# A change to a kernel

A Trainium2 kernel in raw Bass. Each change is traced through the code before it is run; then its result is given, and at the end why.

## The inputs

From the reference program:

~~~python
D_MODEL = 1024
BATCH = 1
SEQ = 256
DEPTH = 2
CHUNK = 64
Q_BLOCK = 128
FOX_HEADS = 4
FOX_HEAD_DIM = 64
SB_HEADS = 4
SB_HEAD_DIM = 64
GDN_HEADS = 4
GDN_KEY_DIM = 128
GDN_VAL_DIM = 128
CONV_WIDTH = 4
FOX_W = FOX_HEADS * FOX_HEAD_DIM
SB_W = SB_HEADS * SB_HEAD_DIM
GDN_KW = GDN_HEADS * GDN_KEY_DIM
GDN_VW = GDN_HEADS * GDN_VAL_DIM
MIX_W = FOX_W + SB_W + GDN_VW
N_BRANCH = 3
FFN_HIDDEN = 2816
N_SUBLAYERS = 3
IN_SIZES = (FOX_W, FOX_W, FOX_W, FOX_HEADS,
            SB_W, SB_W, SB_W,
            2 * GDN_KW + GDN_VW, GDN_HEADS, GDN_HEADS,
            GDN_VW,
            N_BRANCH * D_MODEL)
IN_COLS = sum(IN_SIZES)
DEEPNORM_ALPHA = (2.0 * DEPTH) ** 0.25
DEEPNORM_BETA = (8.0 * DEPTH) ** -0.25
LN_EPS = 1e-5
RMS_EPS = 1e-6
kernel_name = 'hybrid_fox_sb_gdn_macaron_deepnorm'
_drawn_inputs = setup_inputs
def setup_inputs(seed: int = 0) -> dict:
    key = jax.random.key(seed)
    ks = jax.random.split(key, 20)
    f32 = jnp.float32
    def nrm(k, shape, s):
        return jax.random.normal(k, shape, f32) * s
    x = nrm(ks[0], (BATCH, SEQ, D_MODEL), 1.0)
    c = nrm(ks[1], (BATCH, D_MODEL), 1.0)
    w_ada = nrm(ks[2], (DEPTH, D_MODEL, N_SUBLAYERS * 3 * D_MODEL), 0.2 * D_MODEL ** -0.5)
    b_ada = nrm(ks[3], (DEPTH, N_SUBLAYERS * 3 * D_MODEL), 0.02)
    ln_g = 1.0 + nrm(ks[4], (DEPTH, N_SUBLAYERS, D_MODEL), 0.02)
    ln_b = nrm(ks[5], (DEPTH, N_SUBLAYERS, D_MODEL), 0.02)
    ffn_w_up = nrm(ks[6], (DEPTH, 2, D_MODEL, 2 * FFN_HIDDEN), D_MODEL ** -0.5)
    ffn_w_down = nrm(ks[7], (DEPTH, 2, FFN_HIDDEN, D_MODEL), DEEPNORM_BETA * FFN_HIDDEN ** -0.5)
    w_in = nrm(ks[8], (DEPTH, D_MODEL, IN_COLS), D_MODEL ** -0.5)
    b_forget = jax.random.uniform(ks[9], (DEPTH, FOX_HEADS), f32, 1.0, 5.0)
    conv_w = nrm(ks[10], (DEPTH, CONV_WIDTH, 2 * GDN_KW + GDN_VW), CONV_WIDTH ** -0.5)
    gdn_a_log = jnp.log(jax.random.uniform(ks[11], (DEPTH, GDN_HEADS), f32, 1.0, 16.0))
    dt = jnp.exp(jax.random.uniform(ks[12], (DEPTH, GDN_HEADS), f32, math.log(1e-3), math.log(1e-1)))
    gdn_dt_bias = dt + jnp.log(-jnp.expm1(-dt))
    gdn_norm_g = 1.0 + nrm(ks[13], (DEPTH, GDN_VAL_DIM), 0.02)
    w_branch = jnp.concatenate([nrm(ks[14], (DEPTH, FOX_W, D_MODEL), FOX_W ** -0.5),
                                nrm(ks[15], (DEPTH, SB_W, D_MODEL), SB_W ** -0.5),
                                nrm(ks[16], (DEPTH, GDN_VW, D_MODEL), GDN_VW ** -0.5)], axis=1)
    w_o = nrm(ks[17], (DEPTH, D_MODEL, D_MODEL), DEEPNORM_BETA * D_MODEL ** -0.5)
    return {'x': x, 'c': c, 'w_ada': w_ada, 'b_ada': b_ada, 'ln_g': ln_g, 'ln_b': ln_b,
            'ffn_w_up': ffn_w_up, 'ffn_w_down': ffn_w_down, 'w_in': w_in, 'b_forget': b_forget,
            'conv_w': conv_w, 'gdn_a_log': gdn_a_log, 'gdn_dt_bias': gdn_dt_bias,
            'gdn_norm_g': gdn_norm_g, 'w_branch': w_branch, 'w_o': w_o}
def setup_inputs(seed=0):
    import zlib
    import numpy as np
    out = dict(_drawn_inputs(seed))
    spreads = {}
    factors = {'b_ada': 3.203, 'gdn_norm_g': 8.0}
    for name, (base, spread) in spreads.items():
        noise = np.random.default_rng([zlib.crc32(name.encode()), seed]).standard_normal(out[name].shape)
        drawn = base * np.exp(spread * noise) if base else spread * noise
        out[name] = __import__('jax').numpy.asarray(drawn.astype(out[name].dtype))
    for name, factor in factors.items():
        out[name] = (out[name] * factor).astype(out[name].dtype)
    return out
~~~

## The kernel

This version passes the check below. Parts that the changes do not touch are left out, as marked.

~~~python
import math
from contextlib import ExitStack
import concourse.bass as bass
from concourse import mybir
F32 = mybir.dt.float32
F32R = mybir.dt.float32r
ALU = mybir.AluOpType
ACT = mybir.ActivationFunctionType
AX = mybir.AxisListType
ds = bass.ds
P = 128
BIG = 1.0e30
LN_EPS = 1e-5
RMS_EPS = 1e-6
PER = {
# ... lines 16 to 27 left out
    "fox_s": 2, "fox_max": 2, "fox_neg": 2, "fox_rec": 2, "fox_p": 2, "sb_z": 2, "sb_abs": 1, "sb_sp": 1,
    "sb_arg": 1, "g_gu": 2, "g_em": 2, "g_a": 2, "g_mats": 2, "x_tmp": 4, "x_set": 2, "inv_x": 14,
    "ats": 10, "vnew": 3, "o_raw": 1, "o_lo": 2, "ggn": 1, "rhs1": 1,
# ... lines 31 to 42 stand in the diff
    DEPTH = w_in.shape[0]
    HID = w_down.shape[2]
    TAPS = conv_w.shape[1]
    NT = SEQ // P
    KD = D // P
    KH = HID // P
    CW = 256
    NCH = HID // CW
# ... lines 51 to 73 left out
    U_A, U_M, U_B = 0, FFN_U, FFN_U + MIX_U
    UNITS = 2 * FFN_U + MIX_U
    assert UNITS % 2 == 0
# ... lines 77 to 84 stand in the diff
        stage, i = divmod(g, ADA_N)
        return (stage, 2, i) if i < KD else (stage + 1, (i - KD) // KD, i % KD)
    LEVELS = 6
    RAW = 5
    TAIL, LATE, HEAD, SECOND = 6, 3, 4, 2
# ... lines 90 to 99 left out
    with ctx:
        def sb(name, shape, dt=F32, where=None):
            return (where or ctx).enter_context(nc.sbuf_tensor(name, shape, dt))
        with ExitStack() as landing:
            wraw = sb("wraw", [P, RAW, 2048], F32, landing)
        wlo = sb("wlo", [P, RAW, 2048], F32R)
        whi = sb("whi", [P, 4, 1024], F32R)
        aw = sb("aw", [P, 2048])
        hhi = sb("hhi", [P, KD, SEQ], F32R)
        hlo = sb("hlo", [P, KD, SEQ], F32R)
        x = sb("x", [P, NT, D])
        lnw = sb("lnw", [P, NT, D])
        acc = sb("acc", [P, 3 * D])
        gatebc = sb("gatebc", [P, D])
        ident = sb("ident", [P, P])
# ... lines 115 to 122 left out
        cols = sb("cols", [P, 192])
        sc = sb("sc", [P, KD])
        modab = sb("modab", [P, 2, KD])
# ... lines 126 to 130 left out
        mhalf = sb("mhalf", [P, 8])
        epsc = sb("epsc", [P, 1])
        prm = sb("prm", [P, 12])
# ... lines 134 to 140 stand in the diff
            sg = sb("sg", [P, NT, CW], F32, ffn_mem)
            act_t = sb("act_t", [P, NT, CW], F32, ffn_mem)
        gates = sb("gates", [P, NT, 3 * D])
# ... lines 144 to 176 left out
        dec = sb("dec", [P, HEADS])
        dtmp = sb("dtmp", [P, HEADS])
        oss = sb("oss", [P, 8])
# ... lines 180 to 185 stand in the diff
        def hi_view(n):
            return whi[:, HI_SLOT[n], :] if HI_SLOT[n] < 4 else whi2[:, HI_SLOT[n] - 4, :]
        def pre_conv(j):
# ... lines 189 to 191 left out
        pg = ctx.enter_context(nc.psum_tensor("pg", [P, 4, 512], F32))
        pt = ctx.enter_context(nc.psum_tensor("pt", [P, 4, 512], F32))
        qkt = att[:, 0:4, :].rearrange("p a (b s) -> p a b s", b=2)
        val = att[:, 4:6, :]
        ones = tri1[:, 1, :]
        tri = tri1[:, 0, :]
        merged = gates[:, :, 0:D]
        S = {name: ctx.enter_context(nc.semaphore("s_" + name)) for name in
             [*sorted(PER), *ONCE, "fills", "masks", "masks_done", "out"]}
        def counter(l):
            def at(name, k=1):
                return k if l is None else l * PER.get(name, 0) + (OFF.get(name, 0) + k)
            return at
        block = ctx.enter_context(nc.Block())
        @block.sync
        def _(sp):
# ... lines 208 to 224 stand in the diff
                    return wraw[:, slot, :].rearrange("p (k c) -> p k c", k=k)
                def slot(u):
                    return (l * UNITS + u) % RAW
                def free(u):
                    if l * UNITS + u >= RAW:
                        sp.wait_ge(S["w_used"], at("w_used", 2 * (u - RAW) + 2))
# ... lines 231 to 236 left out
                def up_unit(f, u, j, ui):
                    d = w_view(slot(u), 4)
                    src = []
                    for half in (0, 1):
                        w = w_up[l:l + 1, f, ui * 512:(ui + 1) * 512, half * HID + j * CW:half * HID + (j + 1) * CW]
# ... lines 242 to 248 stand in the diff
                    for d in range(DOWN_U):
                        rows(w_down[:, f], u0 + UP_U + d, d * 2 * P)
# ... lines 251 to 286 left out
                sp.dma_start(prm[:, 4:8], dt_bias[l:l + 1, :].broadcast_to((P, HEADS))).then_inc(S["prm_in"], 16)
                sp.dma_start(prm[:, 8:12], a_log[l:l + 1, :].broadcast_to((P, HEADS))).then_inc(S["prm_in"], 16)
                sp.dma_start(nrmg[:, :], norm_g[l:l + 1, :].broadcast_to((P, P))).then_inc(S["prm_in"], 16)
                mixer()
                ffn(1, U_B)
            for t in range(NT):
                sp.wait_ge(S["x_affine"], NT * (STAGES - 1) + t + 1)
                sp.dma_start(out[0, t * P:(t + 1) * P, :], x[:, t, :]).then_inc(S["out"], 16)
# ... lines 295 to 313 stand in the diff
            sel(tri, ALU.is_ge, 0.0, 0, [[1, P]], -1)
            sel(trid[:, :], ALU.is_ge, 0.0, 0, [[-1, P]], 1)
# ... lines 316 to 338 left out
            for b in (0, 1):
                r = slice(64 * b, 64 * b + 64)
                pool.tensor_copy(lev_t[r, :, :], lev_w[r, 0:LEVELS, r]).then_inc(S["fills"], 1)
                pool.tensor_copy(lev1[r, :], lev1_w[r, r]).then_inc(S["fills"], 1)
                pool.tensor_copy(ident2[r, :], ident[r, r]).then_inc(S["fills"], 1)
                pool.wait_ge(S["fills"], 12 + LEVELS + 3 * b)
            pool.memset(epsc[:, :], RMS_EPS).then_inc(S["masks_done"], 1)
            def ada_load(g):
                stage, c, k = ada_row(g)
                la, sa = divmod(stage, 3)
                if g >= 2:
                    pool.wait_ge(S["ada"], g - 1)
# ... lines 351 to 370 stand in the diff
                            pool.dma_start(acc[0:1, c0:c1], b_ada[la:la + 1, sa * 3 * D + c0:sa * 3 * D + c1]).then_inc(S["acc_row"], 16)
                def ln_rows(stage):
                    la, sa = divmod(stage, 3)
                    dst = last_rows if stage == STAGES - 1 else lnw
                    for n, src in enumerate((ln_g, ln_b)):
                        pool.dma_start(dst[:, n, :], src[la:la + 1, sa, :].broadcast_to((P, D))).then_inc(S["ln_rows"], 16)
# ... lines 377 to 385 left out
                def stage_loads(s):
                    stage = 3 * l + s
# ... lines 388 to 408 left out
        EV_Q = [2 * u + 4 for u in CH_U]
        Q_M1 = [39 + 2 * lv for lv in range(LEVELS)]
# ... lines 411 to 417 stand in the diff
                for quarter in (2 * half, 2 * half + 1):
                    n = 4 * (NT * k + t) + quarter + 1
                    for c in (2 * quarter, 2 * quarter + 1):
                        ins = act.activation(lnw[:, t, c * P:(c + 1) * P], pt[:, 2 * t + half, (c % 4) * P:(c % 4 + 1) * P],
                                             ACT.Identity, bias=modab[:, 1, c:c + 1], scale=modab[:, 0, c:c + 1])
                    ins.then_inc(S["h_f32"], 1)
                    act.wait_ge(S["h_f32"], at("h_f32", n))
                    act.activation(hhi[:, 2 * quarter:2 * quarter + 2, t * P:(t + 1) * P],
                                   lnw[:, t, quarter * 256:(quarter + 1) * 256].rearrange("p (k s) -> p k s", k=2),
                                   ACT.Copy).then_inc(S["h_hi"], 1)
            for l in range(DEPTH):
                at = counter(l)
                def split(h, size=1024):
                    n = 2 * UNITS * l + h
                    q, o = n // 2 % RAW, n % 2 * size
                    act.wait_ge(S[f"raw_in{q}"], 32 * (n // (2 * RAW) + 1))
                    if HI_PREV[n] >= 0:
                        act.wait_ge(S["w_used"], 4 + HI_PREV[n] + 1)
# ... lines 436 to 442 stand in the diff
                    act.wait_ge(S["act_T"], at("act_T", f * NCH + c + 1))
                    act.activation(athi[:, 2 * c:2 * c + 2, :], src, ACT.Copy).then_inc(S["act_hi"], 1)
                def gate_bc(stage, b0):
                    act.wait_ge(S["gate_mm"], stage + 1)
                    act.activation(gatebc[:, :], pt[:, b0:b0 + 2, :].rearrange("p b c -> p (b c)"), ACT.Copy).then_inc(S["gate_bc"], 1)
# ... lines 448 to 461 stand in the diff
                        split(h0 + 4 * c + 4)
                        split(h0 + 4 * c + 5)
                        act_hi(f, c - 1)
                        split(h0 + 4 * c + 6)
                    silu(f, u0, 0, NCH - 1)
                    silu(f, u0, 1, NCH - 1)
                    last = (l, s) == (DEPTH - 1, 2)
                    for h in range(4 * NCH + 3, 2 * FFN_U + (0 if last else 2)):
                        split(h0 + h)
                        if h == 4 * NCH + 5:
                            act_hi(f, NCH - 1)
                        if h == 4 * NCH + 18:
                            gate_bc(3 * l + s, 2)
                    if not last:
                        norm_stage(s, u0 + FFN_U)
# ... lines 477 to 520 left out
                def conv_first(j):
                    act.wait_ge(S["mix_ev"], at("mix_ev", CONV_CH[j] + 1))
                    act.wait_ge(S["convw"], at("convw", 1))
                    for c in range(4):
                        ins = act.activation(post_conv(j)[:, c, :], pre_conv(j)[:, c, 1:1 + SEQ], ACT.Copy,
                                             scale=convw[:, 4 * j + c:4 * j + c + 1])
                    ins.then_inc(S["conv0"], 1)
                def squares():
                    act.wait_ge(S["conv_silu"], at("conv_silu", 2))
                    src = cv[:, 0:8, :].rearrange("p c s -> p (c s)")
# ... lines 531 to 547 left out
                def log_rows():
                    act.wait_ge(S["lg"], at("lg", 4))
                    for h in range(HEADS):
                        act.activation(scr[:, h * SEQ:(h + 1) * SEQ], tri1[:, :, :].rearrange("p a s -> p (a s)"), ACT.Copy,
                                       scale=lg[:, 0, h:h + 1]).then_inc(S["lgu"], 1)
                    for h in range(HEADS):
                        act.activation(scr[:, 1024 + h * P:1024 + (h + 1) * P], tri, ACT.Copy,
                                       scale=lg[:, 1, h:h + 1]).then_inc(S["lgu"], 1)
# ... lines 556 to 611 left out
                def kv():
# ... lines 613 to 615 left out
                    for t in range(NT):
                        for h in range(HEADS):
                            ins = act.activation(vn[:, t, h, :], pt[:, 1 + t, h * P:(h + 1) * P], ACT.Copy,
                                                 scale=kb[:, t, h:h + 1])
# ... lines 620 to 642 left out
                def o_sq(t):
                    act.wait_ge(*((S["o0_mm"], at("o0_mm", 1)) if t == 0 else (S["o_raw"], at("o_raw", 1))))
                    src = pt[:, 2, :] if t == 0 else lnw[:, 1, 0:512]
# ... lines 646 to 730 left out
                ffn(0, 0, U_A, l == 0)
                mixer()
                ffn(1, 2, U_B, False)
# ... lines 734 to 744 stand in the diff
                    ins = pe.matmul(dst[32 * m:32 * m + 32, 0:2 * KD], fold[:, :], r[:, m, :], start=True, stop=True)
                ins.then_inc(S["mod_mm"], 1)
            def gate_rows(stage, b0):
                pe.wait_ge(S["ada"], ADA_N * stage + KD)
# ... lines 749 to 752 left out
            def x_transposes(t, k=None):
                for c in range(KD):
                    if k is not None and c % 4 == 0:
                        pe.wait_ge(S["ln_x"], 2 * (NT * k + t) + c // 4 + 1)
                    ins = pe.transpose(pt[:, 2 * t + c // 4, (c % 4) * P:(c % 4 + 1) * P],
# ... lines 758 to 772 stand in the diff
                    for n, (i, j) in enumerate(((0, 0), (0, 1), (1, 0))):
                        ins = pe.matmul(out_ap, a[i], b[j], start=first and n == 0, stop=last and n == 2,
                                        skip_group_check=group)
                    return ins
                def wv(h, size=512):
                    n, m = (1024 if size > 12 else 24), 2 * UNITS * l + h
                    lo = wlo[:, m // 2 % RAW, m % 2 * n:m % 2 * n + n]
                    return [w.rearrange("p (k c) -> p k c", c=size) for w in (hi_view(m)[:, 0:n], lo)]
                def h_part(kt, t):
                    return [h[:, kt, t * P:(t + 1) * P] for h in (hhi, hlo)]
# ... lines 783 to 788 left out
                def act_transposes(c):
                    for t in range(NT):
                        for k in (0, 1):
# ... lines 792 to 800 stand in the diff
                            pe.wait_ge(S["w_lo"], at("w_lo", h0 + q + 1))
                            ins = up_half(h0, 0, q, t)
                            if t == 1:
# ... lines 804 to 812 stand in the diff
                                pe.wait_ge(S["act"], at("act", up0 + 2 * (c - 1)))
                            for t in range(NT):
                                ins = up_half(h0, c, q, t)
# ... lines 816 to 821 stand in the diff
                                act_transposes(c - 1)
                    d0 = 4 * NCH
                    d1 = 2 * FFN_U
                    def down(h, t, ns=(0, 1)):
                        w = wv(h0 + h, 1024)
                        pe.wait_ge(S["w_lo"], at("w_lo", h0 + h + 1))
# ... lines 828 to 854 left out
                    for t in range(NT):
# ... lines 856 to 859 left out
                        if t == 1 and 3 * l + s < STAGES - 1:
                            pe.wait_ge(S["mod_cols"], at("mod_cols", s + 1))
                            x_transposes(0, 3 * l + s)
                        for n in (0, 1):
                            for h in range(d1 - LATE, d1):
                                ins = down(h, t, (n,))
                                if (t, n) == (1, 1):
                                    ins.then_inc(S["w_used"], 1)
# ... lines 868 to 874 stand in the diff
                    h = 2 * (U_M + CH_U[k] + ui) + half
                    b = 2 * (k % 2)
                    pe.wait_ge(S["w_lo"], at("w_lo", h + 1))
# ... lines 878 to 881 left out
                    first, last = (ui, half) == (0, 0), (ui, half) == (1, 1)
# ... lines 883 to 1184 left out
                def mixer():
# ... lines 1186 to 1206 left out
                    for t in range(NT):
# ... lines 1208 to 1219 left out
                        for n in (0, 1):
                            for q in range(q1, q2):
                                ins, = rows_half(q, t, False, q == q2 - 1, (n,))
                                if (t, n) == (1, 1):
                                    ins.then_inc(S["w_used"], 1)
# ... lines 1225 to 1227 left out
                                next_columns(3 * l + 1)
                ffn(0, 0, U_A)
                mixer()
# ... lines 1231 to 1275 stand in the diff
                                         op0=ALU.add, op1=ALU.mult).then_inc(S["mod_a"], 1)
                dve.scalar_tensor_tensor(out=modt[:, :], in0=pt[:, 0, KD:2 * KD], scalar=1.0, in1=b,
                                         op0=ALU.add, op1=ALU.mult).then_inc(S["mod_a"], 1)
                dve.wait_ge(S["mod_a"], at("mod_a", 2 * k + 2))
                dve.tensor_tensor(modab[:, 1, :], modt[:, :], pt[:, 0, 0:KD], ALU.add).then_inc(S["mod_cols"], 1)
            def h_low(at, k, t, half):
                for quarter in (2 * half, 2 * half + 1):
                    c = slice(2 * quarter, 2 * quarter + 2)
                    dve.wait_ge(S["h_hi"], at("h_hi", 4 * (NT * k + t) + quarter + 1))
                    dve.tensor_tensor(hlo[:, c, t * P:(t + 1) * P],
                                      lnw[:, t, quarter * 256:(quarter + 1) * 256].rearrange("p (k s) -> p k s", k=2),
                                      hhi[:, c, t * P:(t + 1) * P].bitcast(F32), ALU.subtract).then_inc(S["h_lo"], 1)
            for l in range(DEPTH):
                at = counter(l)
                def split(h, size=1024):
                    n = 2 * UNITS * l + h
                    a, lo = [w[:, n // 2 % RAW, n % 2 * size:n % 2 * size + size] for w in (wraw, wlo)]
                    dve.wait_ge(S["w_hi"], at("w_hi", h + 1))
                    dve.tensor_tensor(lo, a, hi_view(n)[:, 0:size].bitcast(F32), ALU.subtract).then_inc(S["w_lo"], 1)
                def act_lo(f, c):
                    src = pt[:, c % 2, :].rearrange("p (k s) -> p k s", k=2)
                    dve.wait_ge(S["act_hi"], at("act_hi", f * NCH + c + 1))
                    rows = slice(2 * c, 2 * c + 2)
                    dve.tensor_tensor(atlo[:, rows, :], src, athi[:, rows, :].bitcast(F32), ALU.subtract).then_inc(S["act_lo"], 1)
                def act_mul(f, t, c):
                    k = 2 * (f * NCH + c) + t + 1
                    dve.wait_ge(S["up_silu"], at("up_silu", k))
                    dve.tensor_tensor(act_t[:, t, :], sg[:, t, :], pg[:, 2 * (c % 2) + t, CW:2 * CW], ALU.mult).then_inc(S["act"], 1)
                def ada(g):
                    stage, c, k = ada_row(g)
                    dve.wait_ge(S[f"ada_in{g % 2}"], 16 * (g // 2 + 1))
                    if k:
                        dve.wait_ge(S["ada"], g)
                    elif g:
                        dve.wait_ge(S["acc_row"], 16 + 32 * (g // ADA_N) - (16 if stage == STAGES - 1 and c == 2 else 0))
                    a = acc[:, c * D:(c + 1) * D]
                    dve.scalar_tensor_tensor(out=a, in0=aw[:, (g % 2) * D:(g % 2 + 1) * D], scalar=sc[:, k:k + 1], in1=a,
                                             op0=ALU.mult, op1=ALU.add).then_inc(S["ada"], 1)
                def ada_range(s):
                    stage = 3 * l + s
# ... lines 1316 to 1320 left out
                def shift(stage, t, rows=lnw):
                    dve.wait_ge(S["x_gain"], NT * stage + t + 1)
                    dve.tensor_tensor(x[:, t, :], x[:, t, :], rows[:, 1, :], ALU.add).then_inc(S["x_affine"], 1)
                def affine_part(stage, n):
                    if stage >= 0:
                        (gain, shift)[n % 2](stage, n // 2)
                def ffn(f, s, u0, first):
                    h0 = 2 * u0
# ... lines 1329 to 1343 stand in the diff
                        split(h0 + 4 * c + 4)
                        if g < done:
                            ada(g)
                            g += 1
# ... lines 1348 to 1356 stand in the diff
                            column_parts(3 * l + s + 1, 0)
                    act_mul(f, 0, NCH - 1)
                    act_mul(f, 1, NCH - 1)
                    for h in range(4 * NCH + 3, 2 * FFN_U + (0 if last else 2)):
# ... lines 1361 to 1363 left out
                        if h % 2 == 0 and g < done:
                            ada(g)
                            g += 1
# ... lines 1367 to 1373 stand in the diff
                    scale = 1.0 if s == 1 else 2.0
                    def residual(t, n):
# ... lines 1376 to 1378 left out
                        else:
                            dve.wait_ge(S["w_used"], at("w_used", 2 * u_next))
                        dve.wait_ge(S["gate_bc"], 3 * l + s + 1)
# ... lines 1382 to 1618 left out
                    dve.tensor_tensor(lnw[:, 1, 0:512], gd(0, "at"), pt[:, 0, :], ALU.add).then_inc(S["o_raw"], 1)
# ... lines 1620 to 1670 left out
                def mixer():
                    pad()
                    g, done = ada_range(1)
                    for q in range(SLOTS):
                        i, half = q // 2, q % 2
# ... lines 1676 to 1745 left out
                        if q == 68:
                            merged_lo(1)
# ... lines 1748 to 1754 stand in the diff
                ffn(1, 2, U_B, False)
_INS = ["x", "c", "w_ada", "b_ada", "ln_g", "ln_b", "ffn_w_up", "ffn_w_down", "w_in", "b_forget", "conv_w",
# ... lines 1757 to 1772 left out
~~~

## The check

Each version is built for the chip and then run in the instruction-level simulator with its race detector on. The run must end, and the outputs must be finite and agree with the reference within bounds. A version can fail by a data race, a semaphore race, a deadlock, NaN or inf, wrong values, a read of memory that it has not written, or a refusal by the build. The simulator fills memory that was never written with NaN and refuses most reads of bytes that still belong to an earlier tile.

## Change 1, to the kernel above

~~~diff
--- before.py
+++ after.py
@@ -31,12 +31,12 @@
     "q_s": 1, "y_ev": 12, "o_pre": 2, "o_ms": 2, "o_pw": 2, "o_gated": 2, "merged1": 4, "merged": 4, "m_lo": 2, "x_affine": 6,
 }
 OFF = {
-    "w_used": 4, "ln_xt": 4, "mod_mm": 1, "act_lo": 2, "act": 2, "mod_a": 1,
-    "mod_cols": 1, "h_f32": 8, "h_hi": 8, "h_lo": 8,
+    "w_used": 4, "ln_xt": 4, "mod_mm": 4, "act_lo": 2, "act": 2, "mod_a": 4,
+    "mod_cols": 4, "h_f32": 8, "h_hi": 8, "h_lo": 8,
 }
-ONCE = ["fold", "col_tr", "col_red", "rows_in", "x_in", "acc_zero", "first_row", "cols_T", "cols", "sc_ready", "pro", "ada", "gate_bc", "ada_in0", "ada_in1",
-        "acc_row", "clr", "raw_in0", "raw_in1", "raw_in2", "raw_in3", "raw_in4",
-        *(f"pro_in{u}" for u in range(5))]
+ONCE = ["col_tr", "col_red", "rows_in", "x_in", "first_row", "cols_T", "cols", "sc_ready", "pro", "ada", "gate_bc", "ada_in0",
+        "ada_in1", "acc_row", "clr", "raw_in0", "raw_in1", "raw_in2", "raw_in3", "raw_in4", "early_mm",
+        *(f"pro_in{u}" for u in range(6))]
 def trunk(nc, x_in, c_in, w_ada, b_ada, ln_g, ln_b, w_up, w_down, w_in, b_forget, conv_w,
           a_log, dt_bias, norm_g, w_branch, w_o, out):
     _, SEQ, D = x_in.shape
@@ -77,8 +77,10 @@
     PAIRS = (NCH - 1) // 2
     assert 2 * PAIRS + 1 == NCH
     STAGES = 3 * DEPTH
-    PRO = 8
-    PRO_IN = [0, 0, 1, 1, 2, 2, 3, 4]
+    QUARTERS = 4
+    EARLY = 2
+    QW = D // QUARTERS
+    PRO_IN = [0, 1, 2, 2, 3, 3, 4, 5]
     ADA_N = 3 * KD
     ADA_ALL = KD + ADA_N * (STAGES - 1)
     def ada_row(g):
@@ -134,7 +136,7 @@
         nrmg = sb("nrmg", [P, P])
         sb("line_pad", [P, 16])
         with ExitStack() as first_mem:
-            pro = sb("pro", [P, 8, 2048], F32, first_mem)
+            pro = sb("pro", [P, 2 * QUARTERS, 2048], F32, first_mem)
         with ExitStack() as ffn_mem:
             athi = sb("athi", [P, KH, SEQ], F32R, ffn_mem)
             atlo = sb("atlo", [P, KH, SEQ], F32R, ffn_mem)
@@ -180,6 +182,7 @@
         ors = sb("ors", [P, 8])
         convw = sb("convw", [P, TAPS * 12])
         part_sum = sb("part_sum", [P, 2, 32])
+        bias_c = sb("bias_c", [P, 2 * KD])
         fold = sb("fold", [P, 32])
         spare = gates[:, :, :].rearrange("p t c -> p (t c)")
         sqr = spare[:, 2080:4128]
@@ -208,17 +211,27 @@
             def pair(dst, src, name):
                 for d, s in zip(dst, src):
                     sp.dma_start(d, s).then_inc(S[name], 16)
-            sp.dma_start(lnw[0:8, 0, 384:512], c_in.rearrange("b (k p) -> (b k) p", p=P)).then_inc(S["rows_in"], 16)
-            sp.dma_start(lnw[0:48, 0, 0:128], ln_g.rearrange("l s (k p) -> (l s k) p", p=P)).then_inc(S["rows_in"], 16)
-            sp.dma_start(lnw[0:48, 0, 128:256], ln_b.rearrange("l s (k p) -> (l s k) p", p=P)).then_inc(S["rows_in"], 16)
-            sp.dma_start(lnw[0:96, 0, 256:384], conv_w.rearrange("l t (c p) -> (l t c) p", p=P)).then_inc(S["rows_in"], 16)
-            for u in range(PRO):
-                k, c = u % 4, u // 4
-                sp.dma_start(pro[:, u, :].rearrange("p (k c) -> p k c", k=2),
-                             w_ada[0, 2 * k * P:(2 * k + 2) * P, c * D:(c + 1) * D].rearrange("(k p) c -> p k c", p=P)
-                             ).then_inc(S[f"pro_in{PRO_IN[u]}"], 16)
-                if u == 1:
+            sp.dma_start(gatebc[0:8, 384:512], c_in.rearrange("b (k p) -> (b k) p", p=P)).then_inc(S["rows_in"], 16)
+            sp.dma_start(gatebc[0:16, 512:640], b_ada[0:1, 0:2 * D].rearrange("a (k p) -> (a k) p", p=P)).then_inc(S["rows_in"], 16)
+            def ada_quarter(q):
+                for g in (0, 1):
+                    d = pro[:, 2 * q + g, :].rearrange("p (k n c) -> p k n c", k=4, n=2)
+                    for n in (0, 1):
+                        w = w_ada[0, g * 4 * P:(g + 1) * 4 * P, n * D + q * QW:n * D + (q + 1) * QW]
+                        sp.dma_start(d[:, :, n, :], w.rearrange("(k p) c -> p k c", p=P)).then_inc(S[f"pro_in{PRO_IN[2 * q + g]}"], 16)
+            def early_unit(q):
+                d = wraw[:, q, :].rearrange("p (k n c) -> p k n c", k=2, n=2)
+                for n in (0, 1):
+                    w = w_up[0, 0, q * QW:(q + 1) * QW, n * HID:n * HID + EARLY * CW]
+                    sp.dma_start(d[:, :, n, :], w.rearrange("(k p) c -> p k c", p=P)).then_inc(S[f"raw_in{q}"], 16)
+            for q in range(QUARTERS):
+                ada_quarter(q)
+                if q == 0:
                     sp.dma_start(x[:, :, :], x_in[0].rearrange("(t p) d -> p t d", p=P)).then_inc(S["x_in"], 16)
+                    sp.dma_start(gatebc[0:48, 0:128], ln_g.rearrange("l s (k p) -> (l s k) p", p=P)).then_inc(S["x_in"], 16)
+                    sp.dma_start(gatebc[0:48, 128:256], ln_b.rearrange("l s (k p) -> (l s k) p", p=P)).then_inc(S["x_in"], 16)
+                    sp.dma_start(gatebc[0:96, 256:384], conv_w.rearrange("l t (c p) -> (l t c) p", p=P)).then_inc(S["x_in"], 16)
+                early_unit(q)
             for l in range(DEPTH):
                 at = counter(l)
                 def w_view(slot, k):
@@ -242,7 +255,7 @@
                         src.append(w.rearrange("a (k p) c -> p (a k) c", p=P))
                     pair([d[:, :, 0:CW], d[:, :, CW:2 * CW]], src, f"raw_in{slot(u)}")
                 def ffn(f, u0):
-                    for j in range(NCH):
+                    for j in range(EARLY if (l, f) == (0, 0) else 0, NCH):
                         for ui in (0, 1):
                             free(u0 + 2 * j + ui)
                             up_unit(f, u0 + 2 * j + ui, j, ui)
@@ -295,19 +308,20 @@
             sp.wait_ge(S["out"], 16 * NT)
         @block.gpsimd
         def _(pool):
-            pool.wait_ge(S["acc_zero"], 1)
-            pool.dma_start(acc[0:1, :], b_ada[0:1, 0:3 * D]).then_inc(S["first_row"], 16)
             pool.memset(ident[:, :], 0.0).then_inc(S["fills"], 1)
             pool.wait_ge(S["fills"], 1)
             pool.affine_select(out=ident[:, :], in_=ident[:, :], pattern=[[-1, P]], compare_op=ALU.not_equal, fill=1.0,
                                base=0, channel_multiplier=1).then_inc(S["masks"], 1)
-            lev_w = lnw[:, 1, 0:(LEVELS + 1) * P].rearrange("p (v c) -> p v c", c=P)
+            lev_w = aw[:, 0:(LEVELS + 1) * P].rearrange("p (v c) -> p v c", c=P)
             lev1_w = lev_w[:, LEVELS, :]
             pool.memset(mhalf[:, :], -0.5).then_inc(S["fills"], 1)
             for t, v in ((tri1[:, :, :], 1.0), (trid[:, :], 1.0), (foxm[:, :, :], 0.0),
                          (sbm[:, :, :], 0.0), (incl_t[:, :], 1.0), (lev_w[:, :, :], 0.0)):
                 pool.memset(t, v).then_inc(S["fills"], 1)
             pool.wait_ge(S["fills"], 8)
+            pool.memset(acc[:, 2 * D:3 * D], 0.0).then_inc(S["clr"], 1)
+            pool.wait_ge(S["clr"], 1)
+            pool.dma_start(acc[0:1, 2 * D:3 * D], b_ada[0:1, 2 * D:3 * D]).then_inc(S["first_row"], 16)
             def sel(ap, op, fill, base, pattern, cm):
                 return pool.affine_select(out=ap, in_=ap, pattern=pattern, compare_op=op, fill=fill, base=base,
                                           channel_multiplier=cm).then_inc(S["masks"], 1)
@@ -351,20 +365,21 @@
                 pool.dma_start(aw[:, (g % 2) * D:(g % 2 + 1) * D],
                                w_ada[la, k * P:(k + 1) * P, (3 * sa + c) * D:(3 * sa + c + 1) * D]
                                ).then_inc(S[f"ada_in{g % 2}"], 16)
-            pool.wait_ge(S["pro_in2"], 32)
+            pool.wait_ge(S["masks_done"], 1)
+            pool.wait_ge(S["pro_in5"], 32)
             for g in range(2):
                 ada_load(g)
-            pool.wait_ge(S["col_tr"], 2)
+            pool.wait_ge(S["mod_mm"], QUARTERS)
             pool.memset(acc[:, 0:2 * D], 0.0).then_inc(S["clr"], 1)
-            pool.wait_ge(S["clr"], 1)
+            pool.wait_ge(S["clr"], 2)
             pool.dma_start(acc[0:1, 0:2 * D], b_ada[0:1, 3 * D:5 * D]).then_inc(S["acc_row"], 16)
             for l in range(DEPTH):
                 at = counter(l)
                 def clear(stage):
                     pool.wait_ge(S["gate_mm"], stage + 1)
-                    pool.wait_ge(S["col_tr"], 2 * (stage + 2))
+                    pool.wait_ge(S["col_tr"], 2 * (stage + 1))
                     pool.memset(acc[:, :], 0.0).then_inc(S["clr"], 1)
-                    pool.wait_ge(S["clr"], stage + 2)
+                    pool.wait_ge(S["clr"], stage + 3)
                     for n, c0, c1 in ((stage + 1, 2 * D, 3 * D), (stage + 2, 0, 2 * D)):
                         if n < STAGES:
                             la, sa = divmod(n, 3)
@@ -411,7 +426,18 @@
         @block.scalar
         def _(act):
             act.wait_ge(S["cols_T"], 1)
-            act.activation(sc[:, :], pt[:, 0, 192:200], ACT.Silu).then_inc(S["sc_ready"], 1)
+            act.activation(sc[:, :], pg[:, 0, 0:KD], ACT.Silu).then_inc(S["sc_ready"], 1)
+            def modulate_first(q, t):
+                act.wait_ge(S["mod_cols"], q + 1)
+                act.wait_ge(S["ln_xt"], 2 * t + q // 2 + 1)
+                for c in (2 * q, 2 * q + 1):
+                    ins = act.activation(lnw[:, t, c * P:(c + 1) * P], pt[:, 2 * t + c // 4, (c % 4) * P:(c % 4 + 1) * P],
+                                         ACT.Identity, bias=modab[:, 1, c:c + 1], scale=modab[:, 0, c:c + 1])
+                ins.then_inc(S["h_f32"], 1)
+                act.wait_ge(S["h_f32"], 2 * q + t + 1)
+                act.activation(hhi[:, 2 * q:2 * q + 2, t * P:(t + 1) * P],
+                               lnw[:, t, q * QW:(q + 1) * QW].rearrange("p (k s) -> p k s", k=2),
+                               ACT.Copy).then_inc(S["h_hi"], 1)
             def modulate(at, k, t, half):
                 act.wait_ge(S["mod_cols"], at("mod_cols", k + 1))
                 act.wait_ge(S["ln_xt"], at("ln_xt", 2 * (NT * k + t) + half + 1))
@@ -436,7 +462,10 @@
                     act.activation(hi_view(n)[:, 0:size], wraw[:, q, o:o + size], ACT.Copy).then_inc(S["w_hi"], 1)
                 def silu(f, u0, t, c):
                     name, k = (("up_mm", f * NCH + c + 1), ("w_used", 2 * u0 + 4 * c + 4))[t]
-                    act.wait_ge(S[name], at(name, k))
+                    if (l, f, t, c) == (0, 0, 1, 0):
+                        act.wait_ge(S["early_mm"], 1)
+                    else:
+                        act.wait_ge(S[name], at(name, k))
                     act.activation(sg[:, t, :], pg[:, 2 * (c % 2) + t, 0:CW], ACT.Silu).then_inc(S["up_silu"], 1)
                 def act_hi(f, c):
                     src = pt[:, c % 2, :].rearrange("p (k s) -> p k s", k=2)
@@ -448,14 +477,21 @@
                 def ffn(f, s, u0, first):
                     h0 = 2 * u0
                     if first:
-                        for h in range(3):
+                        for q in range(QUARTERS):
+                            modulate_first(q, 0)
+                            split(2 * q)
+                            modulate_first(q, 1)
+                            split(2 * q + 1)
+                        for h in range(4 * EARLY, 4 * EARLY + 3):
                             split(h)
-                        for t in range(NT):
-                            for half in (0, 1):
-                                modulate(counter(None), 0, t, half)
-                    for h in range(3 if first else 4, 7):
-                        split(h0 + h)
-                    for c in range(1, NCH):
+                        for c in range(EARLY - 1):
+                            silu(f, u0, 0, c)
+                            silu(f, u0, 1, c)
+                            act_hi(f, c)
+                    else:
+                        for h in range(4, 7):
+                            split(h0 + h)
+                    for c in range(EARLY if first else 1, NCH):
                         silu(f, u0, 0, c - 1)
                         silu(f, u0, 1, c - 1)
                         split(h0 + 4 * c + 3)
@@ -734,11 +770,17 @@
         @block.tensor
         def _(pe):
             pe.wait_ge(S["masks"], 1)
-            pe.wait_ge(S["rows_in"], 64)
-            pe.transpose(pt[:, 0, 0:48], lnw[0:48, 0, 0:128], ident[0:48, 0:48]).then_inc(S["w_used"], 4)
-            pe.transpose(pt[:, 0, 48:96], lnw[0:48, 0, 128:256], ident[0:48, 0:48])
-            pe.transpose(pt[:, 0, 96:192], lnw[0:96, 0, 256:384], ident[0:96, 0:96])
-            pe.transpose(pt[:, 0, 192:200], lnw[0:8, 0, 384:512], ident[0:8, 0:8]).then_inc(S["cols_T"], 1)
+            pe.wait_ge(S["rows_in"], 32)
+            pe.transpose(pg[:, 0, 0:KD], gatebc[0:8, 384:512], ident[0:8, 0:8]).then_inc(S["w_used"], 4)
+            pe.transpose(pg[:, 1, 0:2 * KD], gatebc[0:16, 512:640], ident[0:16, 0:16]).then_inc(S["cols_T"], 1)
+            def first_columns(q):
+                d = pg[:, 0, 256:260] if q == 0 else pt[:, 0, 0:4]
+                pe.wait_ge(S["pro"], KD * (q + 1))
+                for part in (0, 1):
+                    for c in (2 * q, 2 * q + 1):
+                        ins = pe.matmul(d[:, 2 * part + c % 2:2 * part + c % 2 + 1],
+                                        acc[:, part * D + c * P:part * D + (c + 1) * P], ones[:, 0:1], start=True, stop=True)
+                ins.then_inc(S["mod_mm"], 1)
             def mod_columns(dst):
                 r = part_sum[:, :, :].rearrange("p a (c m) -> p m (a c)", m=4)
                 for m in range(4):
@@ -758,15 +800,14 @@
                                        x[:, t, c * P:(c + 1) * P], ident[:, :])
                     if c % 4 == 3:
                         ins.then_inc(S["ln_xt"], 1)
-            pe.wait_ge(S["cols"], 1)
-            pe.wait_ge(S["sc_ready"], 1)
-            pe.wait_ge(S["x_in"], 16)
+            pe.wait_ge(S["fills"], 3)
+            first_columns(0)
+            pe.wait_ge(S["x_in"], 64)
             for t in range(NT):
                 x_transposes(t)
-            pe.wait_ge(S["masks_done"], 1)
-            pe.wait_ge(S["fold"], 1)
-            pe.wait_ge(S["col_red"], 2)
-            mod_columns(pg[:, 0, :])
+            pe.transpose(pg[:, 3, 0:48], gatebc[0:48, 0:128], ident[0:48, 0:48])
+            pe.transpose(pg[:, 3, 48:96], gatebc[0:48, 128:256], ident[0:48, 0:48])
+            pe.transpose(pg[:, 3, 96:192], gatebc[0:96, 256:384], ident[0:96, 0:96]).then_inc(S["cols_T"], 1)
             for l in range(DEPTH):
                 at = counter(l)
                 def mm3(out_ap, a, b, first, last, group=False):
@@ -792,9 +833,30 @@
                             ins = pe.transpose(pt[:, c % 2, k * SEQ + t * P:k * SEQ + (t + 1) * P],
                                                act_t[:, t, k * P:(k + 1) * P], ident[:, :])
                     ins.then_inc(S["act_T"], 1)
-                def ffn(f, s, u0):
-                    up0 = f * 2 * NCH
-                    h0 = 2 * u0
+                def early_chunks():
+                    for h in range(2 * QUARTERS):
+                        q, k = h // 2, h % 2
+                        hi, lo = [w.rearrange("p (n c) -> p n c", n=2) for w in (hi_view(h)[:, :], wlo[:, q, k * 1024:(k + 1) * 1024])]
+                        pe.wait_ge(S["w_lo"], h + 1)
+                        for c in range(EARLY):
+                            w = [v[:, :, c * CW:(c + 1) * CW] for v in (hi, lo)]
+                            for t in range(NT):
+                                if c == 0 and k == 0:
+                                    pe.wait_ge(S["h_lo"], 2 * q + t + 1)
+                                if (c, t, h) == (1, 1, 0):
+                                    pe.wait_ge(S["cols"], 2)
+                                if (c, t, k) == (1, 1, 1) and q + 1 < QUARTERS:
+                                    first_columns(q + 1)
+                                ins = mm3(pg[:, 2 * c + t, :].rearrange("p (n c) -> p n c", n=2), h_part(h, t), w,
+                                          h == 0, h == 2 * QUARTERS - 1)
+                                if h == 2 * QUARTERS - 1:
+                                    if t == 0:
+                                        ins.then_inc(S["up_mm"], 1)
+                                    elif c == 0:
+                                        ins.then_inc(S["early_mm"], 1)
+                        ins.then_inc(S["w_used"], 1)
+                    pe.wait_ge(S["masks_done"], 1)
+                def first_chunk(h0, s):
                     for t in range(NT):
                         for q in range(4):
                             pe.wait_ge(S["h_lo"], at("h_lo", 4 * (NT * (s - 1) + t) + q + 1))
@@ -804,9 +866,17 @@
                                 ins.then_inc(S["w_used"], 1)
                             elif q == 3:
                                 ins.then_inc(S["up_mm"], 1)
-                            if t == 0 and q == SECOND and 3 * l + s:
+                            if t == 0 and q == SECOND:
                                 x_transposes(1, 3 * l + s - 1)
-                    for c in range(1, NCH):
+                def ffn(f, s, u0):
+                    up0 = f * 2 * NCH
+                    h0 = 2 * u0
+                    first = 3 * l + s == 0
+                    if first:
+                        early_chunks()
+                    else:
+                        first_chunk(h0, s)
+                    for c in range(EARLY if first else 1, NCH):
                         for q in range(4):
                             pe.wait_ge(S["w_lo"], at("w_lo", h0 + 4 * c + q + 1))
                             if q == 0:
@@ -816,6 +886,8 @@
                                 if q == 3 and t == 0:
                                     ins.then_inc(S["up_mm"], 1)
                             ins.then_inc(S["w_used"], 1)
+                            if first and (c, q) == (EARLY, 0):
+                                act_transposes(0)
                             if q == 1:
                                 pe.wait_ge(S["act"], at("act", up0 + 2 * c))
                                 pe.wait_ge(S["act_lo"], at("act_lo", f * NCH + c - 2))
@@ -868,7 +940,8 @@
                             if (t, n) != (1, 1):
                                 ins.then_inc(S["y_mm"], 1)
                 def next_columns(stage):
-                    pe.wait_ge(S["col_red"], 2 * (stage + 2))
+                    pe.wait_ge(S["cols"], 3)
+                    pe.wait_ge(S["col_red"], 2 * (stage + 1))
                     mod_columns(pt[:, 0, :])
                 def chunk_half(i, half, ts=(0, 1)):
                     k, ui = i // 2, i % 2
@@ -1231,45 +1304,50 @@
                 ffn(1, 2, U_B)
         @block.vector
         def _(dve):
-            dve.memset(acc[:, :], 0.0).then_inc(S["acc_zero"], 1)
-            dve.wait_ge(S["cols_T"], 1)
-            dve.wait_ge(S["sc_ready"], 1)
-            dve.tensor_copy(cols[:, :], pt[:, 0, 0:192]).then_inc(S["cols"], 1)
             dve.memset(modt[:, :], 0.0).then_inc(S["act_lo"], 2)
             dve.memset(modab[:, :, :], 0.0).then_inc(S["act"], 2)
             dve.wait_ge(S["act"], 2)
+            dve.wait_ge(S["cols_T"], 1)
+            dve.tensor_copy(bias_c[:, :], pg[:, 1, 0:2 * KD]).then_inc(S["cols"], 1)
+            dve.wait_ge(S["cols"], 1)
+            dve.wait_ge(S["sc_ready"], 1)
+            def fold_quarter(q):
+                a = acc[:, 0:2 * D].rearrange("p (n c) -> p n c", n=2)[:, :, q * QW:(q + 1) * QW]
+                for k in range(KD):
+                    n = PRO_IN[2 * q + k // 4]
+                    dve.wait_ge(S[f"pro_in{n}"], 32 * PRO_IN.count(n))
+                    w = pro[:, 2 * q + k // 4, k % 4 * 512:(k % 4 + 1) * 512].rearrange("p (n c) -> p n c", n=2)
+                    if k == 0:
+                        dve.tensor_scalar(a, w, sc[:, 0:1], None, ALU.mult).then_inc(S["pro"], 1)
+                    else:
+                        dve.wait_ge(S["pro"], KD * q + k)
+                        dve.scalar_tensor_tensor(out=a, in0=w, scalar=sc[:, k:k + 1], in1=a,
+                                                 op0=ALU.mult, op1=ALU.add).then_inc(S["pro"], 1)
+            def first_cols(q):
+                src = pg[:, 0, 256:260] if q == 0 else pt[:, 0, 0:4]
+                c = slice(2 * q, 2 * q + 2)
+                dve.wait_ge(S["mod_mm"], q + 1)
+                dve.scalar_tensor_tensor(out=modab[:, 0, c], in0=src[:, 2:4], scalar=1.0, in1=bias_c[:, KD + 2 * q:KD + 2 * q + 2],
+                                         op0=ALU.add, op1=ALU.add).then_inc(S["mod_a"], 1)
+                dve.wait_ge(S["mod_a"], q + 1)
+                dve.tensor_tensor(modab[:, 1, c], src[:, 0:2], bias_c[:, 2 * q:2 * q + 2], ALU.add).then_inc(S["mod_cols"], 1)
+            def h_low_first(q, t):
+                dve.wait_ge(S["h_hi"], 2 * q + t + 1)
+                c = slice(2 * q, 2 * q + 2)
+                dve.tensor_tensor(hlo[:, c, t * P:(t + 1) * P],
+                                  lnw[:, t, q * QW:(q + 1) * QW].rearrange("p (k s) -> p k s", k=2),
+                                  hhi[:, c, t * P:(t + 1) * P].bitcast(F32), ALU.subtract).then_inc(S["h_lo"], 1)
             def column_parts(n, part):
-                k = 2 * n + part + 1
-                if n:
-                    dve.wait_ge(S["ada"], ADA_N * (n - 1) + KD * (2 + part))
-                else:
-                    dve.wait_ge(S["pro"], PRO * (1 + part))
+                k = 2 * (n - 1) + part + 1
+                dve.wait_ge(S["ada"], ADA_N * (n - 1) + KD * (2 + part))
                 if k > 1:
                     dve.wait_ge(S["col_red"], k - 1)
                 dve.transpose(lnw[:, 0, :], acc[:, part * D:(part + 1) * D]).then_inc(S["col_tr"], 1)
                 dve.wait_ge(S["col_tr"], k)
                 dve.tensor_reduce(part_sum[:, part, :], lnw[:, 0, :].rearrange("p (b j) -> p b j", j=32), AX.X,
                                   ALU.add).then_inc(S["col_red"], 1)
-            dve.wait_ge(S["masks"], 1)
-            dve.tensor_reduce(fold[:, :], ident[:, :].rearrange("p (q i) -> p i q", q=4), AX.X, ALU.add).then_inc(S["fold"], 1)
-            dve.wait_ge(S["first_row"], 16)
-            for u in range(PRO):
-                dve.wait_ge(S[f"pro_in{PRO_IN[u]}"], 16 * PRO_IN.count(PRO_IN[u]))
-                a = acc[:, u // 4 * D:(u // 4 + 1) * D]
-                for k in (0, 1):
-                    row = 2 * (u % 4) + k
-                    if row:
-                        dve.wait_ge(S["pro"], 2 * u + k)
-                    dve.scalar_tensor_tensor(out=a, in0=pro[:, u, k * D:(k + 1) * D], scalar=sc[:, row:row + 1], in1=a,
-                                             op0=ALU.mult, op1=ALU.add).then_inc(S["pro"], 1)
-                if u % 4 == 3:
-                    column_parts(0, u // 4)
-            def mod_cols(first, at, k, lncol):
+            def mod_cols(at, k, lncol):
                 dve.wait_ge(S["mod_mm"], at("mod_mm", k + 1))
-                if first:
-                    dve.tensor_scalar(modab[:, 0, :], pg[:, 0, KD:2 * KD], 1.0, None, ALU.add).then_inc(S["mod_a"], 1)
-                    dve.tensor_copy(modab[:, 1, :], pg[:, 0, 0:KD]).then_inc(S["mod_cols"], 1)
-                    return
                 g = cols[:, lncol:lncol + KD]
                 b = cols[:, lncol + 48:lncol + 48 + KD]
                 dve.scalar_tensor_tensor(out=modab[:, 0, :], in0=pt[:, 0, KD:2 * KD], scalar=1.0, in1=g,
@@ -1329,15 +1407,29 @@
                     last = 3 * l + s == STAGES - 1
                     g, done = ada_range(s)
                     if first:
-                        for h in range(3):
+                        for q in range(QUARTERS):
+                            fold_quarter(q)
+                            first_cols(q)
+                            if q == 0:
+                                dve.wait_ge(S["cols_T"], 2)
+                                dve.tensor_copy(cols[:, :], pg[:, 3, 0:192]).then_inc(S["cols"], 1)
+                            h_low_first(q, 0)
+                            split(2 * q)
+                            h_low_first(q, 1)
+                            split(2 * q + 1)
+                        for h in range(4 * EARLY, 4 * EARLY + 3):
                             split(h)
-                        mod_cols(True, counter(None), 0, 0)
-                        for t in range(NT):
-                            for half in (0, 1):
-                                h_low(counter(None), 0, t, half)
-                    for h in range(3 if first else 4, 7):
-                        split(h0 + h)
-                    for c in range(1, NCH):
+                        dve.tensor_reduce(fold[:, :], ident[:, :].rearrange("p (q i) -> p i q", q=4), AX.X,
+                                          ALU.add).then_inc(S["cols"], 1)
+                        dve.wait_ge(S["first_row"], 16)
+                        for c in range(EARLY - 1):
+                            act_mul(f, 0, c)
+                            act_mul(f, 1, c)
+                            act_lo(f, c)
+                    else:
+                        for h in range(4, 7):
+                            split(h0 + h)
+                    for c in range(EARLY if first else 1, NCH):
                         act_mul(f, 0, c - 1)
                         act_mul(f, 1, c - 1)
                         split(h0 + 4 * c + 3)
@@ -1348,9 +1440,10 @@
                         split(h0 + 4 * c + 5)
                         act_lo(f, c - 1)
                         split(h0 + 4 * c + 6)
-                        if g < done:
-                            ada(g)
-                            g += 1
+                        for n in range(2 if first and c in (4, 5) else 1):
+                            if g < done:
+                                ada(g)
+                                g += 1
                         if 4 <= c < 8:
                             affine_part(3 * l + s - 1, c - 4)
                         if c == 9 and not last:
@@ -1367,7 +1460,7 @@
                         if h == 4 * NCH + 11 and not last:
                             column_parts(3 * l + s + 1, 1)
                         if h == 2 * FFN_U - 4 and not last:
-                            mod_cols(False, at, s, l * 24 + s * 8)
+                            mod_cols(at, s, l * 24 + s * 8)
                     assert g == done
                     norm_stage(s, u0 + FFN_U)
                 def norm_stage(s, u_next):
@@ -1748,7 +1841,7 @@
                         if q in (61, 64):
                             column_parts(3 * l + 2, (61, 64).index(q))
                         if q == SLOTS - 4:
-                            mod_cols(False, at, 1, l * 24 + 8)
+                            mod_cols(at, 1, l * 24 + 8)
                     norm_stage(1, U_B)
                 ffn(0, 0, U_A, l == 0)
                 mixer()
~~~

### Trace

1. Hunks in order.
 - OFF: mod_mm, mod_a, mod_cols go 1 to 4. ONCE drops fold and acc_zero; adds early_mm and pro_in5.
 - Constants: QUARTERS=4, EARLY=2, QW=256, new PRO_IN.
 - pro keeps 8 slots; bias_c is added, 64 bytes per partition.
 - sync: rows land in gatebc; w_ada arrives by quarters into pro; early up weights go to wraw slots 0 to 3; ffn starts at j=2 for (0,0).
 - gpsimd: level scratch moves from lnw to aw; acc gate row and clr counts change; ada loads wait masks_done and pro_in5.
 - scalar: sc from pg bank 0; modulate_first; new split order; silu special case on early_mm.
 - tensor: transposes to pg 0, 1, 3; first_columns; early_chunks; first_chunk.
 - vector: fold_quarter, first_cols, h_low_first, column_parts renumbered, doubled ada at c 4 and 5.

2. Counter offsets. at(name,k) adds OFF. mod_mm: first_columns increments 4 times, and stage-0 mod_cols waits at(mod_mm,1)=5. mod_a: first_cols adds one per quarter, 4 in all; mod_cols then adds two and waits 4+2. mod_cols adds 4, and modulate waits 4+k+1. h_f32, h_hi and h_lo: 4 quarters by 2 t is 8 each, matching OFF 8. ln_xt: two tiles by two increments is 4. act_lo 2 and act 2 come from the two memsets. w_used 4 comes from the first transpose. All offsets agree.

3. w_used in early_chunks. The loop over h gives 8 increments, one per half, replacing two chunks of 4. Unit u covers halves 2u and 2u+1, so free(u)'s count 2(u-5)+2 still means both halves were read. The ins at that point is the last mm3 for (c,t)=(1,1), and queue order makes it last. Does up_mm keep its count? t=0 at h=7 fires for c=0 and c=1, which is 2; early_mm fires at c=0, t=1.

4. silu waits. silu(0,0,c=0) waits up_mm ≥ 1, given by (c,t)=(0,0). silu(t=1,c=0) waits early_mm ≥ 1. silu(t=0,c=1) waits up_mm 2. silu(t=1,c=1) waits w_used 4+0+4+4=4+8, since k=2u0+4c+4=8 and OFF is 4, which is all eight. These name the last matmuls of each bank.

5. PSUM bank conflicts in early_chunks. The outputs are pg banks 0,1 (c=0) and 2,3 (c=1). Bank 0 also holds sc input [0:8] and first_columns(0) at 256:260; bank 1 holds bias rows; bank 3 holds the cols rows.
 - First write to pg[0] waits w_lo ≥ 1 and h_lo ≥ 1. h_lo(1) follows h_hi, which follows mod_cols 1, so first_cols(0) has finished reading bank 0 (mod_a was waited, mod_cols observed). sc_ready preceded through pro.
 - First write to pg[1], t=1: bias_c copy finished before fold_quarter, since DVE waits cols 1.
 - pg[3] at (1,1,0): wait cols ≥ 2, the second copy.
 First_columns(0) writes bank 0 while ACT may still read sc: it waits pro 8, and pro requires sc_ready, closed. PE writes of bank 0, then bank 1 transposes: cols_T is attached to the second transpose. ACT reads bank 0 after it, DVE bank 1. The transposes to bank 3 touch a bank nobody reads then.

6. first_columns(q≥1) writes pt[:,0,0:4], bank 0 of pt, which holds x transposes of t=0 chunks 0 to 3. For q=1 the call sits at h=1, before (1,1) of h=1. Chunks 0 and 1 of t=0 have been modulated (q=0), but chunks 2 and 3, pt[:,0,256:512], are read only in modulate_first(1,0), after mod_cols 2. The columns 0:4 overwritten belong to chunk 0. Does `start=True` hurt? The Trainium skill on PSUM says first_mm clears bits, not data, so chunks 2 and 3 stay readable.
 Collision: does anyone read pt bank 0 during it? ACT's modulate_first(0,0) reads pt bank 0 and finishes before h_f32 1; PE waited h_lo ≥ 1. modulate_first(0,1) reads pt banks 2,3 only. modulate_first(1,0) waits mod_cols 2, after first_cols(1), which waits mod_mm 2. For q=2, PE waits pro 24, reached after first_cols(1) in DVE order; ACT's modulate_first(1,0) read of bank 0 must be done: PE at h=3 passed h_lo ≥ 3 at h=2, which follows h_hi 3. For q=2 and 3 ACT reads pt banks 1 and 3. DVE first_cols(1) reading pt bank 0 ended before mod_cols 2, which precedes h_lo 3. Clear. The q=1 transposes land before any of this on the same queue.

7. Deadlock trial. DVE: fold(0), first_cols(0) needs first_columns(0), which needs fills 3 (ones is tri1, third fill after ident and mhalf). fills counts are increments by one engine; the third reaches 3 only when three of the fills finished. The first is already waited; mhalf and tri1 are consecutive on Pool. The Trainium skill's GPSIMD page warns that consecutive Pool instructions are no barrier across cores for reads, but a semaphore update waits for all eight cores, and no Pool read is involved here. Then PE needs x_in 64 (four DMAs, all waited) and issues cols_T 2, which DVE wants after first_cols(0). ACT's order modulate_first(q,0), split(2q), modulate_first(q,1), split(2q+1) mirrors DVE's h_low_first and split. At h=1 PE waits pro 16, and DVE reaches fold_quarter(1) after split(1), with no wait on PE in between.

8. Chunk pipeline after the early part. ACT: silu(0), silu(1), act_hi(0) waits act_T 1. PE at c=2, q=0 waits w_lo 9 (half 8, already split) and act 2+2, then writes banks 0,1, then act_transposes(0). No cycle: act_mul(0) needs only the early matmuls. At q=1 it waits act 2+4 for chunk 1 and act_lo 2+0, then transposes chunk 1 to pt bank 1. Does act_mul(1) overwrite act_t under transpose 0? DVE passes act_lo(0) first, which waits act_hi 1, after act_T 1. Does silu(1) overwrite sg? ACT passes act_hi(0), which follows the muls.

9. Overlay of pro with athi, atlo and sg. First writes to sg follow up_mm, which follows first_columns(3), which waited pro 32, the last reader of pro.

10. Weights layout. early_unit(q) half k holds rows q·256+k·128, so kt=2q+k=h, with 512 columns per n; slice c·256 gives chunk c gate and up parts, landing at 0:256 and 256:512 of the bank, as silu and act_mul read. raw_in0 to 3 get 32 each; slot 4 is unit 4 (j=2), and unit 5 waits w_used 6, slot 0 finished.

11. acc and bias. fold_quarter(q) starts with a plain multiply, so no earlier contents are read. The bias is added once through bias_c: shift rows 0:8, scale rows 8:16, matching src 0:2 and 2:4. Pool clears acc[:,0:2D] only after mod_mm 4, and clr reaches 2; clear(stage) waits stage+3. The gate part gets its own memset and row, and DVE waits first_row 16 before ada(0).

12. aw scratch, 7·128=896 columns, is released by masks_done before ada_load. ada count: chunk 1's two are lost, c=4 and 5 add two, so g == done holds. column_parts(1) is k=1,2; next_columns(0) waits col_red 2 and cols 3 (fold). At c=9 ada needs 16; c=2 to 8 give at least that.

13. gatebc is read by PE before gate_bc writes it behind gate_mm on the same PE queue. Left-out lines could wait on x_in or cols with old values; nothing printed does. The 64 added bytes of bias_c cannot be summed.

14. The riskiest access is first_columns(1..3) writing pt bank 0 under live x transposes; the h_lo waits at k=0 and mod_cols order close it, and flags leave data alone. Nothing printed is left open, so a pass is forecast.

Verdict before the run: it passes the check (chance of passing: 80 in 100).

### Result

The version passed the check. It also gave the right result on a Trainium2 chip.

## Why change 1 passed

A near version failed with a data race:

~~~text
PsumBankConflict: PSUM bank conflict (core 0): Activation READ(pg) and the earlier DVE READ(pg) both use PSUM bank 0, partitions 0-31, and nothing orders them: the earlier instruction is DVE instruction #3 and engine Activation is only synchronized with DVE instructions through #0.
Prior Instruction I-10819 : DVE TensorCopy wait:S[s_cols_T]>=1 out=[dt.float32@bias_c_set:[[16, 128], [1, 16]]] in=[dt.float32@pg_set+8:[[2048, 128], [1, 16]]]  update:S[s_cols]++1
Current Instruction I-1099 : ACT Activation wait:S[s_cols_T]>=1 out=[dt.float32@sc_set:[[8, 128], [1, 8]]] in=[dt.float32@pg_set:[[2048, 128], [1, 8]], 0, 1, 0] func=ActivationFunctionType.Silu  update:S[s_sc_ready]++1
~~~

From that version to this one (the hunks that bear on the fault; 3 others are left out):

~~~diff
--- before.py
+++ after.py
@@ -772,8 +772,8 @@
             pe.wait_ge(S["masks"], 1)
             pe.wait_ge(S["rows_in"], 32)
-            pe.transpose(pg[:, 0, 0:KD], lnw[0:8, 0, 384:512], ident[0:8, 0:8]).then_inc(S["w_used"], 4)
-            pe.transpose(pg[:, 0, KD:3 * KD], lnw[0:16, 0, 512:640], ident[0:16, 0:16]).then_inc(S["cols_T"], 1)
+            pe.transpose(pg[:, 0, 0:KD], gatebc[0:8, 384:512], ident[0:8, 0:8]).then_inc(S["w_used"], 4)
+            pe.transpose(pg[:, 1, 0:2 * KD], gatebc[0:16, 512:640], ident[0:16, 0:16]).then_inc(S["cols_T"], 1)
             def first_columns(q):
-                d = pg[:, 3, 256:260] if q == 0 else pt[:, 0, 0:4]
+                d = pg[:, 0, 256:260] if q == 0 else pt[:, 0, 0:4]
                 pe.wait_ge(S["pro"], KD * (q + 1))
                 for part in (0, 1):
@@ -1309,5 +1309,5 @@
             dve.wait_ge(S["act"], 2)
             dve.wait_ge(S["cols_T"], 1)
-            dve.tensor_copy(bias_c[:, :], pg[:, 0, KD:3 * KD]).then_inc(S["cols"], 1)
+            dve.tensor_copy(bias_c[:, :], pg[:, 1, 0:2 * KD]).then_inc(S["cols"], 1)
             dve.wait_ge(S["cols"], 1)
             dve.wait_ge(S["sc_ready"], 1)
@@ -1325,5 +1325,5 @@
                                                  op0=ALU.mult, op1=ALU.add).then_inc(S["pro"], 1)
             def first_cols(q):
-                src = pg[:, 3, 256:260] if q == 0 else pt[:, 0, 0:4]
+                src = pg[:, 0, 256:260] if q == 0 else pt[:, 0, 0:4]
                 c = slice(2 * q, 2 * q + 2)
                 dve.wait_ge(S["mod_mm"], q + 1)
~~~

Two cross-engine reads follow one signal: `cols_T` releases both ScalarE's Silu into `sc` and VectorE's copy into `bias_c`, and neither waits for the other. The later order, `dve.wait_ge(S["sc_ready"], 1)`, comes after the copy.

In the near version both transposes landed in PSUM bank 0: `pg[:, 0, 0:KD]` and `pg[:, 0, KD:3 * KD]`. The message names I-1099 reading `pg_set` for `s_sc_ready` and I-10819 reading `pg_set+8` for `s_cols`, both waiting `s_cols_T` ≥ 1, with "nothing orders them". The columns are disjoint, yet the rule printed in the message goes by bank and partitions. The Trainium skill's PSUM page agrees: two engines on one bank and quadrant collide, reads against reads included.

Here the second transpose writes `pg[:, 1, 0:2 * KD]` and the copy reads `pg[:, 1, 0:2 * KD]`, so ScalarE holds bank 0 and VectorE bank 1. VectorE's later read of bank 0, `src = pg[:, 0, 256:260] if q == 0`, comes after its `sc_ready` wait, and the matmul that fills it waits `pro`, which also follows that wait. The chip run of this version was right; no chip run of the near version is shown.

The trace in hindsight. Step 5 decided it: "ACT reads bank 0 after it, DVE bank 1" is the separation that the near version lacked, and its `sc_ready` through `pro` argument covers the reuse of bank 0 by `first_columns(0)`.

One harmless false detail is in step 6: "modulate_first(0,1) reads pt banks 2,3 only". With q = 0 it takes chunks 0 and 1, so `2 * t + c // 4` gives bank 2 alone.

The other recounts hold, among them 4 + 8 for the silu of t=1, c=1 and 14 + 2 = 16 `ada` steps over chunks 2 to 8. Step 14 ranked `first_columns(1..3)` riskiest; the near run shows the bank of `bias_c` was the tighter place. The result settles step 13's open doubts: left-out waits on `x_in` or `cols`, and the space for `bias_c`.

To carry over. When a change lets one semaphore release two engines onto PSUM results, check that their reads fall in different banks (or quadrants) or are ordered by a wait before the second read; disjoint columns and read-only access do not help.
